# A change to a kernel

A Trainium2 kernel in Tile. Each change is traced through the code before it is run; then its result is given, and at the end why.

## The inputs

From the reference program:

~~~python
D_MODEL = 1024
BATCH = 1
SEQ = 256
DEPTH = 2
BRANCH_WIDTH = D_MODEL // 2
N_BRANCHES = 4
ATT_HEADS = 8
ATT_KV_HEADS = 2
ATT_HEAD_DIM = BRANCH_WIDTH // ATT_HEADS
ROT_DIM = ATT_HEAD_DIM // 4
ROPE_THETA = 500000.0
IDX_HEADS = 4
IDX_HEAD_DIM = 64
INDEX_TOPK = 256
Q_BLOCK = 128
RWKV_HEAD = 64
RWKV_HEADS = BRANCH_WIDTH // RWKV_HEAD
RWKV_DECAY_LORA = 32
RWKV_A_LORA = 32
RWKV_GATE_LORA = 96
RWKV_GN_EPS = 64e-5
POOL_WINDOWS = (2, 4, 8, 16)
POOL_GROUPS = len(POOL_WINDOWS)
POOL_GROUP_DIM = BRANCH_WIDTH // POOL_GROUPS
RET_HEADS = 8
RET_KEY_DIM = BRANCH_WIDTH // 2 // RET_HEADS
RET_VALUE_DIM = BRANCH_WIDTH // RET_HEADS
RET_CHUNK = 128
RET_THETA = 10000.0
RET_GN_EPS = 1e-6
D_FF = 4 * D_MODEL
NORM_EPS = 1e-5
A_COLS = (ATT_HEADS * ATT_HEAD_DIM, ATT_KV_HEADS * ATT_HEAD_DIM, ATT_KV_HEADS * ATT_HEAD_DIM,
          IDX_HEADS * IDX_HEAD_DIM, IDX_HEAD_DIM, IDX_HEADS)
C_COLS = (BRANCH_WIDTH,)
N_A = sum(A_COLS)
N_B = sum(B_COLS)
N_C = sum(C_COLS)
def setup_inputs(seed=0):
    out = dict(first_inputs(seed))
    for name, value in second_inputs(seed + 1).items():
        if name != "x":
            out[name + "_2"] = value
    return out
def setup_inputs(seed=0):
    import zlib
    import numpy as np
    out = dict(_drawn_inputs(seed))
    spreads = {}
    factors = {'rwkv_w2': 2.946,
     'rwkv_a0': 2.865,
     'rwkv_k_k': 2.706,
     'norm_mix_2': 6.007,
     'norm_ffn_2': 4.68,
     'gdn_a_log_2': 3.624,
     'gdn_o_norm_2': 8.0,
     'mla_q_norm_2': 8.0,
     'mla_kv_norm_2': 8.0,
     'final_norm_2': 2.958}
    for name, (base, spread) in spreads.items():
        noise = np.random.default_rng([zlib.crc32(name.encode()), seed]).standard_normal(out[name].shape)
        drawn = base * np.exp(spread * noise) if base else spread * noise
        out[name] = jnp.asarray(drawn.astype(out[name].dtype))
    for name, factor in factors.items():
        out[name] = (out[name] * factor).astype(out[name].dtype)
    return out
~~~

## The kernel

This version passes the check below. Parts that the changes do not touch are left out, as marked.

~~~python
import math
from contextlib import ExitStack
import numpy as np
import concourse.bacc as _bacc
import concourse.bass as bass
import concourse.tile as tile
from concourse import mybir
from concourse.bass_utils import run_bass_kernel_spmd
import concourse._compat as _compat
def _quiet(*args, **kwargs):
    pass
_compat.warn_once_per_call_stack = _quiet
_compat.log.warn_once_per_call_stack = _quiet
try:
    bass.log.warn_once_per_call_stack = _quiet
except Exception:
    pass
F = mybir.dt.float32
R = mybir.dt.float32r
I32 = mybir.dt.int32
U32 = mybir.dt.uint32
U8 = mybir.dt.uint8
AF = mybir.ActivationFunctionType
OP = mybir.AluOpType
AX = mybir.AxisListType
PSUM = bass.MemoryType.PSUM
P = 128
S = 256
D = 1024
W = 512
KAPPA = math.exp(-0.5)
MAGIC = 12582912.0
NEG = -1e30
def chunks_f(w):
    k, n = w.shape
    return w.reshape(k // P, P, n // P, P).transpose(2, 1, 0, 3)
def chunks_t(w):
    k, n = w.shape
    return w.reshape(2, 4, P, n // 256, 256).transpose(3, 0, 2, 1, 4).reshape(-1, P, 4, 256)
def chunks_r(w):
    k, n = w.shape
    return w.reshape(k // P, P, n)
def cols(v):
    return v.reshape(-1, P).T
def inv_freqs():
    f = np.float32
    a = f(500000.0) ** (-np.arange(0, 16, 2, dtype=f) / f(16))
    r = f(1.0) / (f(10000.0) ** np.linspace(0.0, 1.0, 16, dtype=f))
    b = f(10000.0) ** (-np.arange(0, 128, 2, dtype=f) / f(128))
    c = f(10000.0) ** (-np.arange(0, 64, 2, dtype=f) / f(64))
    return [x.astype(f) for x in (a, r, b, c)]
def constants():
# ... lines 53 to 78 left out
    freq = np.tile(np.concatenate(inv_freqs())[None, :], (P, 1))
    iota = np.tile(p[None, :], (P, 1))
# ... lines 81 to 86 left out
    for j in range(7):
        b = 1 << j
        bt, bs = p[:, None] // b, p[None, :] // b
        lev.append((bt % 2 == 1) & (bs == bt - 1))
    masks = np.concatenate([m4.reshape(P, -1), np.stack(lev, 1).reshape(P, -1)], 1).astype(np.float32)
    def flat(d):
        offs, arrs, o = {}, [], 0
        for k, v in d.items():
            v = v.reshape(P, -1)
            offs[k] = (o, v.shape[1])
            o += v.shape[1]
            arrs.append(v)
        return offs, np.ascontiguousarray(np.concatenate(arrs, 1).astype(np.float32))
    return flat(parts), flat(late), masks
(COFF, CARR), (LOFF, LARR), MARR = constants()
MERGE = (2, 3, 0, 1)
def _lay(names):
    o, out = 0, {}
    for n, w in names:
        out[n] = (o, w)
        o += w
    out["_n"] = o
    return out
PV1 = _lay([("an", 8), ("mu", 12), ("mu1", 1), ("mu2", 1), ("w0", 4), ("a0", 4), ("kk", 4), ("ka", 4), ("rk", 4),
            ("lng", 4), ("lnb", 4), ("ps", 4), ("gn", 4), ("gb", 32), ("mn", 8)])
PV2 = _lay([("nm", 8), ("nf", 8), ("mb", 48), ("gd", 2), ("cv", 48), ("on", 1), ("qn", 4), ("kn", 2)])
def pack(a):
    f = np.ascontiguousarray
    o = {}
    L = 2
# ... lines 117 to 131 left out
    for l in range(L):
# ... lines 133 to 136 left out
        mu2[:32, 0] = m(ad0, 32)
        pvs.append(np.concatenate([
            cols(a["attn_norm_g"][l]), cols(m(r0, 512)), cols(m(k0, 512)), cols(m(v0, 512)), mu1, mu2,
            cols(a["rwkv_w0"][l]), cols(a["rwkv_a0"][l]), cols(a["rwkv_k_k"][l]), cols(a["rwkv_k_a"][l]),
            cols(a["rwkv_r_k"][l]), cols(a["rwkv_ln_g"][l]), cols(a["rwkv_ln_b"][l]), cols(a["pool_scale"][l]),
            cols(a["ret_gn_g"][l]), cols(a["gate_b"][l].reshape(-1)), cols(a["mlp_norm_g"][l])], 1))
        sm = np.zeros((P, 1536), np.float32)
# ... lines 144 to 146 left out
        sm[:, 1024:] = a["pool_w"][l].transpose(1, 0, 2).reshape(P, 512)
        sms.append(sm)
    o["pv1"] = f(np.stack(pvs))
    o["sm1"] = f(np.stack(sms))
# ... lines 151 to 185 left out
    o["fin2"] = f(a["final_norm_2"].reshape(1, D))
    pv = []
    for l in range(L):
        d = {"nm": cols(a["norm_mix_2"][l]), "nf": cols(a["norm_ffn_2"][l]), "mb": cols(a["mod_b_2"][l])}
# ... lines 190 to 196 left out
        d["kn"] = cols(a["mla_kv_norm_2"][0])
        pv.append(np.concatenate([d[k] for k in PV2 if k != "_n"], 1))
    o["pv2"] = f(np.stack(pv))
    return o
class K:
    def __init__(s, ctx, tc, I, O, upto):
        s.ctx, s.tc, s.nc, s.I, s.O, s.upto = ctx, tc, tc.nc, I, O, upto
        s.n = 0
        s.dbg = {}
        s.xs_alloc = s.nt_alloc = None
    def pool(s, name, bufs=1, space=None, ctx=None):
        kw = dict(space=space) if space is not None else {}
        return (ctx or s.ctx).enter_context(s.tc.tile_pool(name=name, bufs=bufs, **kw))
    def t(s, pool, shape, dt=F, tag="t", bufs=None):
        s.n += 1
        kw = dict(bufs=bufs) if bufs is not None else {}
        return pool.tile(shape, dt, tag=tag, name=f"{tag}_{s.n}", **kw)
    def mm(s, shape=(P, 512)):
        return s.t(s.pmm, list(shape), F, "mm")
    def sm(s, shape=(P, 512)):
        return s.t(s.psm, list(shape), F, "sm")
    def load_w(s, src, shape):
        nc = s.nc
        n = 1
        for k in shape:
            n *= k
        raw = s.t(s.ring, [P, 1024], F, "raw", bufs=s.RAW)[:, :n]
        hi = s.t(s.ring, [P, 1024], R, "hi", bufs=s.HI)[:, :n]
        lo = s.t(s.ring, [P, 1024], R, "lo", bufs=s.HI)[:, :n]
        nc.sync.dma_start(raw, src)
        nc.scalar.copy(hi, raw)
        nc.vector.tensor_tensor(lo, raw, hi.bitcast(F), op=OP.subtract)
        v = lambda x: x.rearrange("p (a b) -> p a b", b=shape[-1]) if len(shape) == 2 else \
            x.rearrange("p (a b c) -> p a b c", b=shape[1], c=shape[2])
        return v(hi), v(lo)
    def mm3(s, out, lh, ll, rh, rl, start, stop):
        m = s.nc.tensor.matmul
        m(out, lh, rh, start=start, stop=False)
        m(out, lh, rl, start=False, stop=False)
        m(out, ll, rh, start=False, stop=stop)
    def split(s, hi, lo, src, eng=None):
        s.nc.scalar.copy(hi, src)
        s.nc.vector.tensor_tensor(lo, src, hi.bitcast(F), op=OP.subtract)
    def rsqrt(s, out, v, n, tmp):
        nc = s.nc
        nc.scalar.activation(out, v, AF.Ln)
        nc.scalar.activation(out, out, AF.Exp, scale=-0.5)
        nc.vector.tensor_tensor(tmp, out, out, op=OP.mult)
        nc.vector.tensor_tensor(tmp, tmp, v, op=OP.mult)
        nc.vector.tensor_scalar(tmp, tmp, -0.5, 1.5, op0=OP.mult, op1=OP.add)
        nc.vector.tensor_tensor(out, out, tmp, op=OP.mult)
    def setup(s):
        nc, I = s.nc, s.I
        s.RAW, s.HI = 4, 3
        s.pst = s.pool("pst")
        s.ring = s.pool("ring")
        s.pmm = s.pool("pmm", 4, PSUM)
        s.psm = s.pool("psm", 4, PSUM)
        s.x = s.t(s.pst, [P, 2, D], F, "x")
        nc.sync.dma_start(s.x, I["x"].rearrange("(t p) d -> p t d", p=P))
        cst = s.t(s.pst, [P, CARR.shape[1]], F, "cst")
        nc.sync.dma_start(cst, I["cst"])
        s.msk = s.t(s.pst, [P, MARR.shape[1]], U8, "msk")
        for i in range(2):
            mf = s.t(s.ring, [P, 1024], F, "raw", bufs=s.RAW)[:, :704]
            nc.sync.dma_start(mf, I["msk"][:, i * 704:(i + 1) * 704])
            nc.vector.tensor_copy(s.msk[:, i * 704:(i + 1) * 704], mf)
        s.c = {k: cst[:, o:o + n] for k, (o, n) in COFF.items()}
        s.ident = s.c["ident"]
        s.sel8 = s.c["sel8"].rearrange("p (b h) -> p b h", b=4)
        s.selg = s.c["selg"].rearrange("p (b h) -> p b h", b=8)
        s.selt8 = s.c["selt8"].rearrange("p (b h) -> p b h", b=4)
        s.mask4 = s.msk[:, :512]
        s.mlev = s.msk[:, 512:].rearrange("p (l c) -> p l c", l=7)
        s.ones = s.t(s.pst, [P, 1], F, "ones")
        nc.vector.memset(s.ones, 1.0)
        s.eps = {}
        for i, v in enumerate((1e-5, 1e-6, 64e-5)):
            s.eps[v] = s.t(s.pst, [P, 1], F, f"eps{i}")
            nc.vector.memset(s.eps[v], v)
        nf = COFF["freq"][1]
        pos = s.t(s.pst, [P, 2, 2], I32, "pos")
        nc.sync.dma_start(pos, I["pos"])
        posf = s.t(s.pst, [P, 2, 2], F, "posf")
        nc.vector.tensor_copy(posf, pos)
        s.cos = s.t(s.pst, [P, 2, nf], F, "cos")
        s.sin = s.t(s.pst, [P, 2, nf], F, "sin")
        with s.tc.tile_pool(name="rope", bufs=1) as rp:
            ang = s.t(rp, [P, 2, nf], F, "ang")
            q = s.t(rp, [P, 2, nf], F, "q")
            for t in range(2):
                nc.vector.tensor_scalar(ang[:, t, :24], s.c["freq"][:, :24], posf[:, 0, t:t + 1], None, op0=OP.mult)
                nc.vector.tensor_scalar(ang[:, t, 24:], s.c["freq"][:, 24:], posf[:, 1, t:t + 1], None, op0=OP.mult)
            c1 = 6.28125
            c2 = float(np.float32(2 * math.pi - c1) // np.float32(2.0 ** -22) * 2.0 ** -22)
            c2 = round((2 * math.pi - c1) * 2 ** 17) / 2.0 ** 17
            c3 = 2 * math.pi - c1 - c2
            nc.vector.tensor_scalar(q, ang, 1.0 / (2 * math.pi), MAGIC, op0=OP.mult, op1=OP.add)
            nc.vector.tensor_scalar(q, q, MAGIC, None, op0=OP.subtract)
            for c in (c1, c2, c3):
                nc.vector.scalar_tensor_tensor(ang, q, -c, ang, op0=OP.mult, op1=OP.add)
            lim = 3.1415925
            nc.vector.tensor_scalar(q, ang, lim, -lim, op0=OP.min, op1=OP.max)
            nc.scalar.activation(s.sin, q, AF.Sin)
            nc.vector.tensor_scalar(ang, ang, math.pi / 2, None, op0=OP.add)
            nc.vector.tensor_scalar(q, ang, math.pi, -2 * math.pi, op0=OP.is_gt, op1=OP.mult)
            nc.vector.tensor_tensor(ang, ang, q, op=OP.add)
            nc.vector.tensor_scalar(q, ang, lim, -lim, op0=OP.min, op1=OP.max)
            nc.scalar.activation(s.cos, q, AF.Sin)
    def rstd(s, pool, x, eps):
        nc = s.nc
        ss = s.t(pool, [P, 2], F, "ss", bufs=2)
        tmp = s.t(pool, [P, 2], F, "rt", bufs=2)
        out = s.t(pool, [P, 2], F, "rs", bufs=2)
        for t in range(2):
            junk = s.xs_alloc() if s.xs_alloc else s.t(pool, [P, D], F, "o4", bufs=s.O4)
            nc.scalar.activation(junk, x[:, t, :], AF.Square, accum_out=ss[:, t:t + 1])
        nc.vector.tensor_scalar(ss, ss, 1.0 / D, eps, op0=OP.mult, op1=OP.add)
        s.rsqrt(out, ss, 2, tmp)
        return out
    def norm_T(s, pool, eps, scale, bias=None):
        nc = s.nc
        rs = s.rstd(pool, s.x, eps)
        hi = s.t(s.pst, [P, 8, S], R, "hT", bufs=1)
        lo = s.t(s.pst, [P, 8, S], R, "lT", bufs=1)
        xs = []
        for t in range(2):
            y = s.xs_alloc() if s.xs_alloc else s.t(pool, [P, D], F, "o4", bufs=s.O4)
            nc.vector.tensor_scalar(y, s.x[:, t, :], rs[:, t:t + 1], None, op0=OP.mult)
            xs.append(y)
        for k2 in range(4):
            ps = s.mm((P, 2, S))
            for j in range(2):
                for t in range(2):
                    k = 2 * k2 + j
                    nc.tensor.transpose(ps[:, j, t * P:(t + 1) * P], xs[t][:, k * P:(k + 1) * P], s.ident)
            for j in range(2):
                k = 2 * k2 + j
                if bias is None:
                    nc.scalar.activation(hi[:, k, :], ps[:, j, :], AF.Copy, scale=scale[:, k:k + 1])
                    nc.vector.scalar_tensor_tensor(lo[:, k, :], ps[:, j, :], scale[:, k:k + 1],
                                                   hi[:, k, :].bitcast(F), op0=OP.mult, op1=OP.subtract)
                else:
                    y = s.nt_alloc() if s.nt_alloc else s.t(pool, [P, S], F, "nt", bufs=2)
                    nc.vector.tensor_scalar(y, ps[:, j, :], scale[:, k:k + 1], bias[:, k:k + 1],
                                            op0=OP.mult, op1=OP.add)
                    s.split(hi[:, k, :], lo[:, k, :], y)
        return hi, lo
    def proj_f(s, out, w, h):
        for k in range(8):
            s.mm3(out, w[0][:, k, :], w[1][:, k, :], h[0][:, k, :], h[1][:, k, :], k == 0, k == 7)
    def proj_t(s, out, w, h, t):
        for k in range(8):
            a, b = w[k // 4]
            sl = slice(t * P, (t + 1) * P)
            s.mm3(out, h[0][:, k, sl], h[1][:, k, sl], a[:, k % 4, :], b[:, k % 4, :], k == 0, k == 7)
    def block1(s):
        nc, I = s.nc, s.I
        with ExitStack() as ctx:
            s.b1 = s.pool("b1", ctx=ctx)
            late = s.t(s.b1, [P, LARR.shape[1]], F, "late")
            nc.sync.dma_start(late, I["cst1"])
            s.l = {k: late[:, o:o + n] for k, (o, n) in LOFF.items()}
            for l in range(2):
                s.layer1(l)
                if s.upto == f"b1l{l}":
                    return
            s.final(s.b1, "fin1", 1e-5)
    def final(s, pool, name, eps):
        nc = s.nc
        fw = s.t(pool, [P, D], F, "o4", bufs=s.O4)
        src = s.I[name]
        nc.sync.dma_start(fw, bass.AP(tensor=src.tensor, offset=src.offset, ap=[[0, P], [1, D]]))
        rs = s.rstd(pool, s.x, eps)
        for t in range(2):
            nc.vector.scalar_tensor_tensor(s.x[:, t, :], s.x[:, t, :], rs[:, t:t + 1], fw, op0=OP.mult, op1=OP.mult)
    def pvs(s, l):
        pv = s.t(s.b1, [P, PV1["_n"]], F, "pv", bufs=2)
        s.nc.sync.dma_start(pv, s.I["pv1"][l])
        return {k: pv[:, v[0]:v[0] + v[1]] for k, v in PV1.items() if k != "_n"}
    def weave(s, *gens):
        live = [[g, w, 0.0] for g, w in gens]
        while live:
            live.sort(key=lambda e: e[2])
            e = live[0]
            try:
                next(e[0])
                e[2] += e[1]
            except StopIteration:
                live.remove(e)
    def layer1(s, l):
        nc, I, b1 = s.nc, s.I, s.b1
        v = s.pvs(l)
        sm = s.t(b1, [P, 1536], F, "smw", bufs=1)
        nc.sync.dma_start(sm, I["sm1"][l])
        s.h = s.norm_T(b1, 1e-5, v["an"])
        s.wf, s.wt = I["wf"][l], I["wt"][l]
        s.lora(v, sm)
        s.mg = s.t(b1, [P, 8, S], F, "mg", bufs=1)
        o_b = s.o_pair()
        s.weave((s.rwkv(v, sm, o_b), s.SHARE[0]), (s.others(l, v, sm), s.SHARE[1]))
        for _ in s.merge(l, v, 3, o_b):
            pass
        items = []
        for i in range(2):
            mh = s.t(b1, [P, 4, S], R, "o4", bufs=s.O4)
            ml = s.t(b1, [P, 4, S], R, "o4", bufs=s.O4)
            for k in range(0, 4, 2):
                s.split(mh[:, k:k + 2, :], ml[:, k:k + 2, :], s.mg[:, 4 * i + k:4 * i + k + 2, :])
            items += [(mh[:, k, :], ml[:, k, :], I["wo"][l][4 * i + k]) for k in range(4)]
        s.rows_out(items)
        s.mlp(l, v)
    SHARE = (1.0, 4.0)
    def others(s, l, v, sm):
        for n, f in enumerate((lambda o: s.poolb(v, sm, o), lambda o: s.ret(v, o), s.dsa)):
            o = s.o_pair()
            yield from f(o)
            yield from s.merge(l, v, n, o)
    def f_chunk(s, i):
        return s.load_w(s.wf[i].rearrange("p a b -> p (a b)"), (8, P))
    def f_pair(s, i):
        ps = s.mm((P, 2, S))
        for j in range(2):
            s.proj_f(ps[:, j, :], s.f_chunk(i + j), s.h)
        return ps
    def t_cols(s, i):
        w = [s.load_w(s.wt[2 * i + j].rearrange("p a b -> p (a b)"), (4, 256)) for j in range(2)]
        out = []
        for t in range(2):
            ps = s.mm((P, 256))
            s.proj_t(ps, w, s.h, t)
            out.append(ps)
        return out
    def acc4(s):
        return [[s.sm() for n in range(2)] for t in range(2)]
    def rows_step(s, acc, ah, al, w, start, stop):
        for t in range(2):
            for n in range(2):
                s.mm3(acc[t][n], ah[:, t * P:(t + 1) * P], al[:, t * P:(t + 1) * P],
                      w[0][:, n * 512:(n + 1) * 512], w[1][:, n * 512:(n + 1) * 512], start, stop)
    def add_acc(s, acc, g=None, pool=None):
        nc = s.nc
        for t in range(2):
            for n in range(2):
                xs = s.x[:, t, n * 512:(n + 1) * 512]
                if g is None:
                    nc.vector.tensor_tensor(xs, xs, acc[t][n], op=OP.add)
                else:
                    y = s.t(pool, [P, 512], F, "o2", bufs=s.O2)
                    nc.vector.tensor_tensor(y, acc[t][n], g[:, n * 512:(n + 1) * 512], op=OP.mult)
                    nc.gpsimd.tensor_tensor(xs, xs, y, op=OP.add)
    def rows_out(s, items, g=None, pool=None):
        acc = s.acc4()
        n = len(items)
        for i, (ah, al, src) in enumerate(items):
            w = s.load_w(src, (1, 1024))
            s.rows_step(acc, ah, al, (w[0][:, 0, :], w[1][:, 0, :]), i == 0, i == n - 1)
        s.add_acc(acc, g, pool)
    def mlp(s, l, v):
        nc, I, b1 = s.nc, s.I, s.b1
        h = s.norm_T(b1, 1e-5, v["mn"])
        acc = s.acc4()
        q = []
        def down():
            j, ah, al = q.pop(0)
            for i in range(2):
                k = 2 * j + i
                w = s.load_w(I["dn"][l][k], (1, 1024))
                s.rows_step(acc, ah[:, i, :], al[:, i, :], (w[0][:, 0, :], w[1][:, 0, :]), k == 0, k == 31)
        for j in range(16):
            ps = s.mm((P, 2, S))
            for i in range(2):
                w = s.load_w(I["up"][l][2 * j + i].rearrange("p a b -> p (a b)"), (8, P))
                s.proj_f(ps[:, i, :], w, h)
            r = s.t(b1, [P, 2, S], F, "gate", bufs=s.GATE)
            ah = s.t(b1, [P, 2, S], R, "o2", bufs=s.O2)
            al = s.t(b1, [P, 2, S], R, "sq", bufs=s.SQ)
            nc.scalar.activation(r, ps, AF.Relu)
            nc.vector.tensor_tensor(r, r, ps, op=OP.mult)
            s.split(ah, al, r)
            q.append((j, ah, al))
            if j >= 1:
                down()
        while q:
            down()
        s.add_acc(acc)
    def merge(s, l, v, n, o):
        nc, b1 = s.nc, s.b1
        oh, ol = o
        br = MERGE[n]
        for half in range(2):
            g = []
            for i in range(2 * half, 2 * half + 2):
                ps = s.f_pair(22 + n * 8 + 2 * i)
                gt = s.t(b1, [P, 2, S], F, "gate", bufs=s.GATE)
                for j in range(2):
                    b = br * 8 + 2 * i + j
                    nc.scalar.activation(gt[:, j, :], ps[:, j, :], AF.Identity, bias=v["gb"][:, b:b + 1])
                g.append(gt)
                yield
            for gt in g:
                nc.scalar.activation(gt, gt, AF.Sigmoid)
            for i, gt in zip(range(2 * half, 2 * half + 2), g):
                w = s.load_w(s.I["wb"][l][br][i].rearrange("p a b c -> p (a b c)"), (2, 4, P))
                ps = s.mm((P, 2, S))
                for j in range(2):
                    for k in range(4):
                        s.mm3(ps[:, j, :], w[0][:, j, k, :], w[1][:, j, k, :], oh[:, k, :], ol[:, k, :],
                              k == 0, k == 3)
                m = s.mg[:, 2 * i:2 * i + 2, :]
                if n == 0:
                    nc.vector.tensor_tensor(m, gt, ps, op=OP.mult)
                else:
                    nc.vector.tensor_tensor(gt, gt, ps, op=OP.mult)
                    nc.gpsimd.tensor_tensor(m, m, gt, op=OP.add)
                yield
    def o_pair(s):
        return (s.t(s.b1, [P, 4, S], R, "oh", bufs=s.OB), s.t(s.b1, [P, 4, S], R, "ol", bufs=s.OB))
    OB, O4, O2, RA, SQ, GATE, UM = 2, 5, 4, 14, 6, 3, 1
    def o4(s, shape):
        return s.t(s.b1, [P] + list(shape), F, "o4", bufs=s.O4)
    def o2(s, shape):
        return s.t(s.b1, [P] + list(shape), F, "o2", bufs=s.O2)
    def ra(s, shape=(S,)):
        return s.t(s.b1, [P] + list(shape), F, "ra", bufs=s.RA)
    def poolb(s, v, sm, o):
        nc = s.nc
        oh, ol = o
        pad = 16
        w = pad + S
        pc = s.o4((4, w))
        nc.gpsimd.memset(pc[:, :, :pad], 0.0)
        for i in range(2):
            nc.scalar.copy(pc[:, 2 * i:2 * i + 2, pad:], s.f_pair(14 + 2 * i))
            yield
        p16 = s.l["pool16"].rearrange("p (g t) -> p g t", g=4)
        y = s.o4((4, w))
        nc.gpsimd.memset(y[:, :, :pad], 0.0)
        nc.gpsimd.tensor_tensor(y[:, :, 1:], pc[:, :, 1:], pc[:, :, :w - 1], op=OP.add)
        res = s.o4((4, S))
        z = s.o4((3, w))
        for g in range(4):
            sh = 1 << (g + 1)
            nc.vector.scalar_tensor_tensor(res[:, g, 16:], y[:, g, pad + 16:], 1.0 / sh, pc[:, g, pad + 16:],
                                           op0=OP.mult, op1=OP.subtract)
            nc.vector.tensor_tensor(res[:, g, :16], y[:, g, pad:pad + 16], p16[:, g, :], op=OP.mult)
            nc.vector.tensor_tensor(res[:, g, :16], res[:, g, :16], pc[:, g, pad:pad + 16], op=OP.subtract)
            if g < 3:
                m = 3 - g
                nc.gpsimd.tensor_copy(z[:, :m, :], y[:, g + 1:, :])
                nc.gpsimd.tensor_tensor(y[:, g + 1:, sh:], z[:, :m, sh:], z[:, :m, :w - sh], op=OP.add)
            yield
        pw = sm[:, 1024:].rearrange("p (g c) -> p g c", g=4)
        for i in range(2):
            ps = s.sm((P, 2, S))
            for j in range(2):
                g = 2 * i + j
                nc.tensor.matmul(ps[:, j, :], pw[:, g, :], res[:, g, :], start=True, stop=True)
            for j in range(2):
                g = 2 * i + j
                nc.scalar.activation(oh[:, g, :], ps[:, j, :], AF.Copy, scale=v["ps"][:, g:g + 1])
                nc.vector.scalar_tensor_tensor(ol[:, g, :], ps[:, j, :], v["ps"][:, g:g + 1], oh[:, g, :].bitcast(F),
                                               op0=OP.mult, op1=OP.subtract)
            yield
# ... lines 561 to 575 left out
    def dsa(s, o):
        nc, b1 = s.nc, s.b1
        oh, ol = o
        qk = [s.o4((16, 64)) for t in range(2)]
        vat = s.t(b1, [P, 2, 128], F, "vat", bufs=1)
        wi = s.wi
# ... lines 582 to 591 left out
        for t in range(2):
# ... lines 593 to 595 left out
            yield
        qkT = [s.o4((4, S)) for _ in range(2)]
        blk = lambda k: qkT[k // 4][:, k % 4, :]
        for k2 in range(4):
# ... lines 600 to 607 left out
        for t in range(2):
            nk = (t + 1) * P
            q = slice(t * P, (t + 1) * P)
            acc = None
            for e in range(2):
                ps = s.sm((P, 2, S))
# ... lines 614 to 616 left out
                for b in range(2):
                    hh = 2 * b + e
                    y = s.t(b1, [P, S], F, "ix", bufs=3)
                    nc.vector.tensor_scalar(y[:, :nk], ps[:, b, :nk], 0.0, wi[:, t, 64 + hh:65 + hh],
                                            op0=OP.max, op1=OP.mult)
                    if acc is None:
                        acc = y
                    else:
                        nc.gpsimd.tensor_tensor(acc[:, :nk], acc[:, :nk], y[:, :nk], op=OP.add)
            yield
            nc.vector.scalar_tensor_tensor(acc[:, nk - P:nk], cbd, 3e8, acc[:, nk - P:nk], op0=OP.mult, op1=OP.add)
            m8 = s.t(b1, [P, 8], F, "m8", bufs=2)
            for r in range(8):
                nc.vector.max(m8, acc[:, :nk])
                nc.vector.match_replace(acc[:, :nk], m8, acc[:, :nk], -3.4e38)
                if r % 2:
                    yield
            nc.vector.tensor_scalar(acc[:, :nk], acc[:, :nk], -3.35e38, NEG, op0=OP.is_gt, op1=OP.mult)
            nc.vector.tensor_tensor(acc[:, nk - P:nk], acc[:, nk - P:nk], cbd, op=OP.add)
            for g in range(2):
                p = s.o4((4, S))
                rows = slice(g * 64, g * 64 + 64)
                per = 512 // nk
                for b0 in range(0, 4, per):
# ... lines 641 to 643 left out
                    for b in range(per):
                        nc.vector.scalar_tensor_tensor(p[:, b0 + b, :nk], ps[:, b, :], 0.125, acc[:, :nk],
                                                       op0=OP.mult, op1=OP.add)
                yield
                s.softmax(b1, p, 4, nk)
                yield
                yield from s.attend(p, 4, t, [vat[:, kt, g * 64:g * 64 + 64] for kt in range(2)],
                                    oh[g * 64:g * 64 + 64, :, q], ol[g * 64:g * 64 + 64, :, q], s.o2,
                                    slice(g * 64, g * 64 + 64))
    def attend1(s, p, H, t, vs, oh, ol, alloc):
        nc = s.nc
        pT = []
        for kt in range(t + 1):
# ... lines 657 to 660 left out
            nc.scalar.copy(y, ps)
            pT.append(y)
            yield
        ps = s.sm((P, H, P))
# ... lines 665 to 668 left out
        nc.vector.tensor_tensor(ol, ps, oh.bitcast(F), op=OP.subtract)
        yield
    def attend(s, p, H, t, vs, oh, ol, alloc, rows):
        nc = s.nc
        pT = []
        for kt in range(t + 1):
# ... lines 675 to 678 left out
            nc.scalar.copy(y, ps)
            pT.append(y)
            yield
        ps = s.sm((P, H, P))
# ... lines 683 to 686 left out
        nc.vector.tensor_tensor(ol, ps[rows], oh.bitcast(F), op=OP.subtract)
        yield
    def softmax(s, pool, p, H, nk, scale=1.0):
        nc = s.nc
        mx = s.t(pool, [P, 8], F, "mx", bufs=2)
        sm = s.t(pool, [P, 8], F, "sx", bufs=2)
        nc.vector.tensor_reduce(mx[:, :H], p[:, :, :nk], axis=AX.X, op=OP.max)
        nc.vector.tensor_scalar(mx[:, :H], mx[:, :H], -scale, None, op0=OP.mult)
        for b in range(H):
            nc.scalar.activation(p[:, b, :nk], p[:, b, :nk], AF.Exp, bias=mx[:, b:b + 1], scale=scale,
                                 accum_out=sm[:, b:b + 1])
        nc.vector.reciprocal(sm[:, :H], sm[:, :H])
        for b in range(H):
            nc.vector.tensor_scalar(p[:, b, :nk], p[:, b, :nk], sm[:, b:b + 1], None, op0=OP.mult)
    def ret(s, v, o_out):
        nc, b1 = s.nc, s.b1
        oh, ol = o_out
        rqk = s.o4((2, 16, 32))
        rv = s.o4((2, 512))
        fl = lambda a: a.rearrange("p h d -> p (h d)")
        for i in range(4):
# ... lines 708 to 715 left out
        yield
        qkT = s.o4((4, S))
        for k2 in range(2):
            ps = s.sm((P, 2, S))
# ... lines 720 to 730 left out
        ps = s.sm((P, 2, 64))
# ... lines 732 to 768 left out
        sg = s.o4((4, S))
# ... lines 770 to 786 left out
        ps = s.sm((P, n, S))
        for j in range(n):
            nc.tensor.matmul(ps[:, j, :], s.c["bd64"], y[:, j, :], start=True, stop=True)
        nc.vector.tensor_tensor(y, y, ps, op=OP.subtract)
# ... lines 791 to 793 left out
        ps = s.sm((P, n, S))
        for j in range(n):
            nc.tensor.matmul(ps[:, j, :], s.selt8[:2 * n, j, :], rs, start=True, stop=True)
        nc.vector.tensor_tensor(y, y, ps, op=OP.mult)
    def head_sum(s, n, sq):
        ps = s.sm((2 * n, S))
        for j in range(n):
            s.nc.tensor.matmul(ps, s.sel8[:, j, :2 * n], sq[:, j, :], start=j == 0, stop=j == n - 1)
        return ps
    def head_rsqrt(s, pool, n, sq, scale, eps, floor=None):
        nc = s.nc
        ps = s.head_sum(n, sq)
        rs = s.t(pool, [2 * n, S], F, "h8", bufs=2)
        tm = s.t(pool, [2 * n, S], F, "h8t", bufs=1)
        vv = s.t(pool, [2 * n, S], F, "h8v", bufs=1)
        if floor is not None:
            nc.vector.tensor_scalar(vv, ps, floor, None, op0=OP.max)
        else:
            nc.vector.tensor_scalar(vv, ps, scale, eps, op0=OP.mult, op1=OP.add)
        s.rsqrt(rs, vv, S, tm)
        return rs
    def lora(s, v, sm):
        nc, b1 = s.nc, s.b1
        TT = nc.vector.tensor_tensor
        STT = nc.vector.scalar_tensor_tensor
# ... lines 819 to 822 left out
        ps = s.f_pair(0)
# ... lines 824 to 826 left out
        ps = s.sm((P, 2, P))
# ... lines 828 to 836 left out
        nc.scalar.activation(d1[96:, :], d1[96:, :], AF.Tanh)
        nc.scalar.activation(d1[:96, :], d1[:96, :], AF.Sigmoid)
        s.d1, s.d2 = d1, d2
    def rwkv(s, v, sm, o):
        for b in range(4):
            yield from s.rwkv_block(b, v, sm, o)
    def rwkv_block(s, B, v, sm, o):
        nc, b1 = s.nc, s.b1
        oh, ol = o
        TT = nc.vector.tensor_tensor
        STT = nc.vector.scalar_tensor_tensor
        TS = nc.vector.tensor_scalar
        ACT = nc.scalar.activation
# ... lines 850 to 852 left out
        raw = s.t(b1, [P, 3, 1 + S], F, "raw3", bufs=1)
# ... lines 854 to 856 left out
        yield
        ps = s.mm((P, S))
        s.proj_f(ps, s.f_chunk(i0 + 2), s.h)
        nc.scalar.copy(raw[:, 2, 1:], ps)
        yield
        mix = []
        for i in range(3):
# ... lines 864 to 866 left out
            STT(m, m, v["mu"][:, 4 * i + B:4 * i + B + 1], b, op0=OP.mult, op1=OP.add)
            mix.append(m)
        r, k, vv = mix
        yield
        sg, a = ra(), ra()
        ps = s.sm((P, S))
        nc.tensor.matmul(ps, sm[96:, B * P:(B + 1) * P], d1[96:, :], start=True, stop=True, tile_position=(96, 0))
        ACT(sg, ps, AF.Sigmoid, bias=vc("w0"))
        ps = s.sm((P, S))
        nc.tensor.matmul(ps, sm[:32, 512 + B * P:512 + (B + 1) * P], d2, start=True, stop=True)
        ACT(a, ps, AF.Sigmoid, bias=vc("a0"))
        yield
        kk, sq = ra(), ra((1, S))
# ... lines 880 to 882 left out
        ps = s.sm((P, S))
        nc.tensor.matmul(ps, s.selt8[:2, 0, :], rs, start=True, stop=True)
        TT(kk, kk, ps, op=OP.mult)
# ... lines 886 to 888 left out
        for c in range(2):
            cc = slice(c * P, (c + 1) * P)
            nc.vector.tensor_tensor_scan(x[:, cc], ones, sg[:, cc], 0.0, op0=OP.mult, op1=OP.add)
        ch = lambda z: z.rearrange("p (c t) -> p c t", c=2)
        hs = s.t(b1, [P, 2], F, "hs", bufs=2)
# ... lines 894 to 900 left out
        xm = ra()
        nc.gpsimd.tensor_tensor(xm, x, sg, op=OP.subtract)
        e1, e2, e3 = ra(), ra(), ra()
        ACT(e3, x, AF.Exp, scale=-KAPPA)
# ... lines 905 to 920 left out
        ps = s.head_sum(1, rk)
        b2 = s.t(b1, [2, S], F, "b2", bufs=1)
        nc.scalar.copy(b2, ps)
        ps = s.sm((P, S))
        nc.tensor.matmul(ps, s.selt8[:2, 0, :], b2, start=True, stop=True)
        bonus = ra()
        TT(bonus, vv, ps, op=OP.mult)
        yield
        tokm = []
        for src in (nB, Kh, vv):
# ... lines 931 to 934 left out
            nc.scalar.copy(y, ps)
            tokm.append(y)
            yield
        nBt, Kt, Vt = tokm
        um = s.t(b1, [P, 4, 4, P], F, "um", bufs=s.UM)
# ... lines 940 to 951 left out
        box = []
        yield from s.tri_inverse(b1, [um[:, u, 0, :] for u in range(4)], box)
        xt = box[0]
        m1 = None
        yt = ra((1, S))
        for c in range(2):
# ... lines 958 to 969 left out
            U = s.t(b1, [P, 2, 64], F, "rhs", bufs=4)
# ... lines 971 to 991 left out
        ps = s.sm((P, S))
# ... lines 993 to 996 left out
        TT(y, y, ps, op=OP.mult)
        s.split(oh[:, B, :], ol[:, B, :], y)
        yield
    def tri_inverse(s, pool, nLT, box):
        nc = s.nc
        n = len(nLT)
        idb = s.ident[:, None, :].to_broadcast([P, n, P])
        def sq(tag="sq"):
            return s.t(pool, [P, 4, P], F, tag, bufs=s.SQ)
        x = xt = None
        for lev in range(7):
            iy = sq()
            nc.gpsimd.tensor_copy(iy[:, :n, :], idb)
            ps = s.sm((P, 4, P))
            for u in range(n):
                nc.tensor.matmul(ps[:, u, :], nLT[u], s.ident if lev == 0 else x[:, u, :], start=True, stop=True)
            nc.vector.copy_predicated(iy[:, :n, :], s.mlev[:, lev, :][:, None, :].to_broadcast([P, n, P]), ps[:, :n, :])
            if lev > 0 and lev < 6:
                ps = s.sm((P, 4, P))
                for u in range(n):
                    nc.tensor.matmul(ps[:, u, :], xt[:, u, :], iy[:, u, :], start=True, stop=True)
                xn = sq()
                nc.scalar.copy(xn[:, :n, :], ps[:, :n, :])
            ps = s.sm((P, 4, P))
            for u in range(n):
                if lev == 0:
                    nc.tensor.transpose(ps[:, u, :], iy[:, u, :], s.ident)
                else:
                    nc.tensor.matmul(ps[:, u, :], iy[:, u, :], xt[:, u, :], start=True, stop=True)
            xtn = sq()
            nc.vector.tensor_copy(xtn[:, :n, :], ps[:, :n, :])
            x, xt = (iy if lev == 0 else (xn if lev < 6 else None)), xtn
            yield
        box.append(xt)
    def block2(s):
        nc, I = s.nc, s.I
        s.cond = s.t(s.pst, [P, 8], F, "cond")
        nc.sync.dma_start(s.cond, I["c"])
        sg = s.t(s.pst, [P, 8], F, "csg")
        nc.scalar.activation(sg, s.cond, AF.Sigmoid)
        nc.vector.tensor_tensor(s.cond, s.cond, sg, op=OP.mult)
        s.pv2, s.mod = [], []
        s.O4 = 3
        for l in range(2):
            pv = s.t(s.pst, [P, PV2["_n"]], F, f"pv2_{l}")
            nc.sync.dma_start(pv, I["pv2"][l])
            s.pv2.append({k: pv[:, v[0]:v[0] + v[1]] for k, v in PV2.items() if k != "_n"})
        for l in range(2):
            with ExitStack() as ctx:
                s.b1 = b = s.pool(f"mix{l}", ctx=ctx)
                for _ in s.modulate(l):
                    pass
                sc, sh, g = s.mod_cols(b, l, 0)
                s.h = s.norm_T(b, 1e-6, sc, sh)
                o = (s.t(b, [P, 8, S], R, "ohh", bufs=1), s.t(b, [P, 8, S], R, "oll", bufs=1))
                if l == 0:
                    s.hybrid(o)
                    src = I["hyo"]
                else:
                    s.mla(o)
                    src = I["mlo"]
                gr = s.row_of(s.t(b, [P, D], F, "o4", bufs=s.O4), g)
                s.rows_out([(o[0][:, k, :], o[1][:, k, :], src[k]) for k in range(8)], gr, b)
            if s.upto == f"b2l{l}_mix":
                return
            with ExitStack() as ctx:
                s.peer(s.pool(f"peer{l}", ctx=ctx), l)
            if s.upto == f"b2l{l}":
                return
        with ExitStack() as ctx:
            s.final(s.pool("fin", ctx=ctx), "fin2", 1e-6)
    def modulate(s, l):
        nc = s.nc
        m = s.t(s.pst, [P, 48], F, f"mod{l}")
        s.mod.append(m)
        for j in range(6):
            acc = s.t(s.b1, [P, D], F, "o4", bufs=s.O4)
            for k in range(8):
                raw = s.t(s.ring, [P, 1024], F, "raw", bufs=s.RAW)
                nc.sync.dma_start(raw, s.I["modw"][l][j][k])
                if k == 0:
                    nc.vector.tensor_scalar(acc, raw, s.cond[:, k:k + 1], None, op0=OP.mult)
                else:
                    nc.vector.scalar_tensor_tensor(acc, raw, s.cond[:, k:k + 1], acc, op0=OP.mult, op1=OP.add)
                yield
            ps = s.sm((P, 8))
            for k in range(8):
                nc.tensor.matmul(ps[:, k:k + 1], acc[:, k * P:(k + 1) * P], s.ones, start=True, stop=True)
            mb = s.pv2[l]["mb"][:, j * 8:(j + 1) * 8]
            nc.vector.tensor_tensor(m[:, j * 8:(j + 1) * 8], ps, mb, op=OP.add)
            yield
    def mod_cols(s, pool, l, half):
        m = s.mod[l]
        sh, sc, g = (m[:, (3 * half + i) * 8:(3 * half + i + 1) * 8] for i in range(3))
        y = s.t(pool, [P, 8], F, "mcol", bufs=2)
        s.nc.vector.scalar_tensor_tensor(y, sc, 1.0, s.pv2[l]["nf" if half else "nm"], op0=OP.add, op1=OP.mult)
        return y, sh, g
    def row_of(s, row, col):
        nc = s.nc
        for i in range(2):
            ps = s.mm((P, 4, P))
            for j in range(4):
                c = col[:, 4 * i + j:4 * i + j + 1]
                nc.tensor.matmul(ps[:, j, :], c.to_broadcast([P, P]), s.ident, start=True, stop=True)
            nc.scalar.copy(row[:, i * 512:(i + 1) * 512], ps.rearrange("p j c -> p (j c)"))
        return row
    def hybrid(s, o):
        s.wf, s.wt = s.I["hyf"], s.I["hyt"]
        s.weave((s.gdn(o), 1.0), (s.moba(o), 1.0))
    def gdn(s, o):
        nc, b1 = s.nc, s.b1
        TT = nc.vector.tensor_tensor
        STT = nc.vector.scalar_tensor_tensor
        TS = nc.vector.tensor_scalar
        ACT = nc.scalar.activation
        v = s.pv2[0]
        t1 = lambda tag, shape, bufs: s.t(b1, [P] + list(shape), F, tag, bufs=bufs)
        ps = s.mm((P, S))
        s.proj_f(ps, s.f_chunk(0), s.h)
        bg = s.t(b1, [64, S], F, "bg")
        ab = s.t(b1, [64, S], F, "ab")
        gc = s.t(b1, [64, S], F, "gc")
        r4 = slice(32, 36)
        ACT(bg[0:4], ps[0:4], AF.Sigmoid)
        TS(bg[r4], ps[r4], v["gd"][r4, 1:2], None, op0=OP.add)
        ACT(ab[r4], bg[r4], AF.Abs)
# ... lines 1123 to 1141 left out
        ps = s.sm((P, 2, 4))
# ... lines 1143 to 1148 left out
        for b in range(0, 12, 2):
# ... lines 1150 to 1152 left out
            for j in range(2):
# ... lines 1154 to 1156 left out
                for i in range(1, 4):
                    STT(z, raw[:, j, i:i + S], w(i), z, op0=OP.mult, op1=OP.add)
            sg = t1("sil", (2, S), 2)
            ACT(sg, y[:, b:b + 2, :], AF.Sigmoid)
            nc.gpsimd.tensor_tensor(y[:, b:b + 2, :], y[:, b:b + 2, :], sg, op=OP.mult)
            yield
        zs = t1("zs", (4, S), 1)
        for b in range(0, 4, 2):
            ps = s.f_pair(13 + b)
            ACT(zs[:, b:b + 2, :], ps, AF.Sigmoid)
            TT(zs[:, b:b + 2, :], zs[:, b:b + 2, :], ps, op=OP.mult)
            yield
        ps = s.sm((8, S))
# ... lines 1170 to 1184 left out
        of = t1("of", (4, S), 1)
        for hp in range(2):
# ... lines 1187 to 1237 left out
            box = []
            yield from s.tri_inverse(b1, [um[:, u // 2, u % 2, 0, :] for u in range(4)], box)
            xt = box[0]
            ps = s.sm((P, 2, P))
# ... lines 1242 to 1269 left out
        ps = s.sm((8, S))
# ... lines 1271 to 1287 left out
    def moba(s, o):
        nc, b1 = s.nc, s.b1
# ... lines 1290 to 1294 left out
        T = []
        for i in range(2):
# ... lines 1297 to 1300 left out
            for k2 in range(2):
# ... lines 1302 to 1306 left out
                yield
            T.append(y)
        qT, kT = T
        for t in range(2):
# ... lines 1311 to 1322 left out
            q = slice(t * P, (t + 1) * P)
            yield from s.attend1(p, 4, t, lambda b, kt: qkv[2][:, kt, b, :], o[0][:, 4:8, q], o[1][:, 4:8, q], s.o2)
    def causal(s, p, ps, nk, scale):
        nc = s.nc
        n = p.shape[1]
        if nk > P:
            nc.scalar.mul(p[:, :, :nk - P], ps[:, :, :nk - P], scale)
        nc.vector.scalar_tensor_tensor(p[:, :, nk - P:], ps[:, :, nk - P:], scale,
                                       s.c["cbd"][:, None, :].to_broadcast([P, n, P]), op0=OP.mult, op1=OP.add)
    def mla(s, o):
        nc, I, b1 = s.nc, s.I, s.b1
# ... lines 1334 to 1350 left out
        ps = s.sm((P, S))
# ... lines 1352 to 1385 left out
        for i in range(4):
            w = s.load_w(I["uqn"][i].rearrange("p a b c -> p (a b c)"), (2, 4, P))
            ps = s.mm((P, 2, S))
            for j in range(2):
                for k in range(4):
                    s.mm3(ps[:, j, :], w[0][:, j, k, :], w[1][:, j, k, :], qh[:, k, :], ql[:, k, :], k == 0, k == 3)
            nc.scalar.copy(qn[:, 2 * i:2 * i + 2, :], ps)
        for i in range(2):
            w = s.load_w(I["ukn"][i].rearrange("p a b c -> p (a b c)"), (4, 2, P))
            for j2 in range(2):
                ps = s.mm((P, 2, S))
                for jj in range(2):
                    j = 2 * j2 + jj
# ... lines 1399 to 1403 left out
        for i in range(2):
            w = s.load_w(I["uqr"][i].rearrange("p a b -> p (a b)"), (4, 256))
            for t in range(2):
                ps = s.mm((P, 256))
                sl = slice(t * P, (t + 1) * P)
                for k in range(4):
# ... lines 1410 to 1423 left out
        for i in range(2):
            w = s.load_w(I["ukv"][i].rearrange("p a b -> p (a b)"), (2, 512))
            for t in range(2):
                ps = s.mm()
                sl = slice(t * P, (t + 1) * P)
                for k in range(2):
# ... lines 1430 to 1432 left out
        def heads(t, e):
# ... lines 1434 to 1447 left out
            yield
            yield from s.attend1(p, 4, t, lambda b, kt: val[:, kt, 2 * b + e, :], o[0][:, e:e + 7:2, q],
                                 o[1][:, e:e + 7:2, q], s.o2)
        s.weave((heads(0, 0), 1.0), (heads(0, 1), 1.0))
        s.weave((heads(1, 0), 1.0), (heads(1, 1), 1.0))
    def peer(s, pool, l):
        nc, I = s.nc, s.I
        TT = nc.vector.tensor_tensor
        TS = nc.vector.tensor_scalar
        ACT = nc.scalar.activation
# ... lines 1458 to 1474 left out
        s.b1 = pool
# ... lines 1476 to 1482 left out
        def select():
# ... lines 1484 to 1489 left out
            for hf in range(2):
                sk = s.t(s.ring, [P, 1024], F, "raw", bufs=s.RAW)
                nc.sync.dma_start(sk, I["sk"][l][hf].rearrange("p a b -> p (a b)"))
                for t in range(2):
                    for b0 in range(0, 8, 4):
# ... lines 1495 to 1501 left out
            for t in range(2):
# ... lines 1503 to 1541 left out
                for z in range(2):
# ... lines 1543 to 1553 left out
                    nc.vector.tensor_reduce(af, eq, axis=AX.X, op=OP.add)
                    outs.append(af)
                    yield
                ps = s.sm((P, 3, P))
# ... lines 1558 to 1563 left out
        def up():
            src = I["pu"][l]
            for b in range(0, P, 2):
                ps = s.mm((P, 2, S))
                for j in range(2):
                    w = s.load_w(src[b + j].rearrange("p a b -> p (a b)"), (8, P))
                    s.proj_f(ps[:, j, :], w, s.h)
                ACT(av[:, b // 2].rearrange("p t j -> p j t"), ps, AF.Gelu)
                yield
        gs = select()
        for _ in range(8):
            next(gs)
        s.weave((gs, 1.0), (up(), 1.5))
        b2 = s.t(s.pst, [P, 4, 4, P], F, "hT", bufs=1)
        lt = s.t(s.pst, [P, 2048], F, "lT", bufs=1)
        b1 = lt[:, :1536].rearrange("p (n t c) -> p n t c", n=3, t=4)
        NB = 8
# ... lines 1581 to 1588 left out
        for n in range(S // 4):
            sl = slice(4 * n, 4 * n + 4)
            if 4 * n % NB == 0:
# ... lines 1592 to 1595 left out
                TT(w8[:, z], w8[:, z], col(wT[:, gs], 8), op=OP.mult)
            o2, o1 = b2[:, n % 4], b1[:, n % 3]
            for j in range(3):
                ACT(o2[:, j, :], it, AF.Abs, bias=i2T[:, 4 * n + j:4 * n + j + 1], scale=-1.0)
# ... lines 1600 to 1602 left out
            sh = [P, 4, 16, 8]
            nc.gpsimd.tensor_tensor(o1.rearrange("p t (a b) -> p t a b", a=16), a16[:, z, q, :, None].to_broadcast(sh),
                                    w8[:, z, q, None, :].to_broadcast(sh), op=OP.mult)
            ps = s.mm((P, 4, P))
            for j in range(4):
                nc.tensor.matmul(ps[:, j, :], o2[:, j, :], o1[:, j, :], start=True, stop=True)
            a = av[:, :, sl, :]
            TT(a, a, ps.rearrange("p t (b j) -> p b t j", j=2), op=OP.mult)
        ah = s.t(s.pst, [P, 4, 2, S], R, "hT", bufs=1)
        al = s.t(s.pst, [P, 4, 2, S], R, "lT", bufs=1)
        acc = s.acc4()
        for b in range(0, P, 2):
            q = (b // 2) % 4
            s.split(ah[:, q], al[:, q], av[:, b // 2].rearrange("p t j -> p j t"))
            for j in range(2):
                w = s.load_w(I["pw"][l][b + j], (1, 1024))
                s.rows_step(acc, ah[:, q, j, :], al[:, q, j, :], (w[0][:, 0, :], w[1][:, 0, :]),
                            b + j == 0, b + j == P - 1)
        gr = s.row_of(flat[:, :D], g)
        ptr[0] = 4 * D
        for t in range(2):
            for n in range(2):
                xs = s.x[:, t, n * 512:(n + 1) * 512]
                y = arena((512,))
                TT(y, acc[t][n], gr[:, n * 512:(n + 1) * 512], op=OP.mult)
                nc.gpsimd.tensor_tensor(xs, xs, y, op=OP.add)
def body(tc, I, O, upto="all"):
    with ExitStack() as ctx:
        k = K(ctx, tc, I, O, upto)
        k.setup()
        if not upto.startswith("b2") or True:
            k.block1()
        if not upto.startswith("b1"):
            k.block2()
        for t in range(2):
            tc.nc.sync.dma_start(O["out"][t * P:(t + 1) * P, :], k.x[:, t, :])
def build(upto="all", shapes=None):
    nc = _bacc.Bacc("TRN2", target_bir_lowering=False, num_devices=1)
    I = {}
    for n, a in shapes.items():
        I[n] = nc.dram_tensor(n, a.shape, mybir.dt.from_np(a.dtype), kind="ExternalInput").ap()
    O = {"out": nc.dram_tensor("out", (S, D), F, kind="ExternalOutput").ap()}
    with tile.TileContext(nc) as tc:
        body(tc, I, O, upto)
    nc.finalize()
    return nc
def kernel(**inputs):
    a = {k: np.asarray(v) for k, v in inputs.items()}
    arrays = pack(a)
    nc = build("all", arrays)
    res = run_bass_kernel_spmd(nc, [arrays], core_ids=[0])
    return res.results[0]["out"].reshape(1, S, D)
~~~

## The check

Each version is built for the chip and then run in the instruction-level simulator with its race detector on. The run must end, and the outputs must be finite and agree with the reference within bounds. A version can fail by a data race, a semaphore race, a deadlock, NaN or inf, wrong values, a read of memory that it has not written, or a refusal by the build. The simulator fills memory that was never written with NaN and refuses most reads of bytes that still belong to an earlier tile. Tile gives a tile its slot at its first write; tiles of one tag take their slots in the order in which the code first writes them, while other ready work may be reordered; a deadlock over slots is found when the kernel is built. The race detector takes semaphore waits and drains, with what follows from them, as order. Queue order serves between TensorE's matmuls and transposes, except in the row-tile case below; on another engine it does not order a compute instruction's write after an earlier compute instruction's read, whatever the distance. It also counts as data races, when nothing orders them, two engines on one PSUM bank and 32-partition quadrant, reads included; two matmuls from different row tiles of one tiling mode into one bank and quadrant; and two Pool instructions in which different Q7 cores both read or both write the same 16 partitions, the cores being counted from each operand's start partition. A wait on an engine's compute instruction covers its earlier compute instructions. Most reads of SBUF or PSUM bytes last written under another tensor's name are refused, padding included.

## Change 1, to the kernel above

~~~diff
--- before.py
+++ after.py
@@ -303,6 +303,18 @@
             nc.vector.tensor_tensor(ang, ang, q, op=OP.add)
             nc.vector.tensor_scalar(q, ang, lim, -lim, op0=OP.min, op1=OP.max)
             nc.scalar.activation(s.cos, q, AF.Sin)
+    def setup2(s):
+        nc, I = s.nc, s.I
+        s.cond = s.t(s.pst, [P, 8], F, "cond")
+        nc.sync.dma_start(s.cond, I["c"])
+        sg = s.t(s.pst, [P, 8], F, "csg")
+        nc.scalar.activation(sg, s.cond, AF.Sigmoid)
+        nc.vector.tensor_tensor(s.cond, s.cond, sg, op=OP.mult)
+        s.pv2, s.mod = [], []
+        for l in range(2):
+            pv = s.t(s.pst, [P, PV2["_n"]], F, f"pv2_{l}")
+            nc.sync.dma_start(pv, I["pv2"][l])
+            s.pv2.append({k: pv[:, v[0]:v[0] + v[1]] for k, v in PV2.items() if k != "_n"})
     def rstd(s, pool, x, eps):
         nc = s.nc
         ss = s.t(pool, [P, 2], F, "ss", bufs=2)
@@ -405,7 +417,7 @@
                 s.split(mh[:, k:k + 2, :], ml[:, k:k + 2, :], s.mg[:, 4 * i + k:4 * i + k + 2, :])
             items += [(mh[:, k, :], ml[:, k, :], I["wo"][l][4 * i + k]) for k in range(4)]
         s.rows_out(items)
-        s.mlp(l, v)
+        s.weave((s.mlp(l, v), 1.0), (s.modulate(l), 1.1))
     SHARE = (1.0, 4.0)
     def others(s, l, v, sm):
         for n, f in enumerate((lambda o: s.poolb(v, sm, o), lambda o: s.ret(v, o), s.dsa)):
@@ -463,11 +475,13 @@
                 k = 2 * j + i
                 w = s.load_w(I["dn"][l][k], (1, 1024))
                 s.rows_step(acc, ah[:, i, :], al[:, i, :], (w[0][:, 0, :], w[1][:, 0, :]), k == 0, k == 31)
+                yield
         for j in range(16):
             ps = s.mm((P, 2, S))
             for i in range(2):
                 w = s.load_w(I["up"][l][2 * j + i].rearrange("p a b -> p (a b)"), (8, P))
                 s.proj_f(ps[:, i, :], w, h)
+                yield
             r = s.t(b1, [P, 2, S], F, "gate", bufs=s.GATE)
             ah = s.t(b1, [P, 2, S], R, "o2", bufs=s.O2)
             al = s.t(b1, [P, 2, S], R, "sq", bufs=s.SQ)
@@ -476,9 +490,9 @@
             s.split(ah, al, r)
             q.append((j, ah, al))
             if j >= 1:
-                down()
+                yield from down()
         while q:
-            down()
+            yield from down()
         s.add_acc(acc)
     def merge(s, l, v, n, o):
         nc, b1 = s.nc, s.b1
@@ -1030,22 +1044,10 @@
         box.append(xt)
     def block2(s):
         nc, I = s.nc, s.I
-        s.cond = s.t(s.pst, [P, 8], F, "cond")
-        nc.sync.dma_start(s.cond, I["c"])
-        sg = s.t(s.pst, [P, 8], F, "csg")
-        nc.scalar.activation(sg, s.cond, AF.Sigmoid)
-        nc.vector.tensor_tensor(s.cond, s.cond, sg, op=OP.mult)
-        s.pv2, s.mod = [], []
         s.O4 = 3
-        for l in range(2):
-            pv = s.t(s.pst, [P, PV2["_n"]], F, f"pv2_{l}")
-            nc.sync.dma_start(pv, I["pv2"][l])
-            s.pv2.append({k: pv[:, v[0]:v[0] + v[1]] for k, v in PV2.items() if k != "_n"})
         for l in range(2):
             with ExitStack() as ctx:
                 s.b1 = b = s.pool(f"mix{l}", ctx=ctx)
-                for _ in s.modulate(l):
-                    pass
                 sc, sh, g = s.mod_cols(b, l, 0)
                 s.h = s.norm_T(b, 1e-6, sc, sh)
                 o = (s.t(b, [P, 8, S], R, "ohh", bufs=1), s.t(b, [P, 8, S], R, "oll", bufs=1))
@@ -1069,8 +1071,9 @@
         nc = s.nc
         m = s.t(s.pst, [P, 48], F, f"mod{l}")
         s.mod.append(m)
+        both = s.t(s.b1, [P, 2, D], F, "mg", bufs=1)
         for j in range(6):
-            acc = s.t(s.b1, [P, D], F, "o4", bufs=s.O4)
+            acc = both[:, j % 2]
             for k in range(8):
                 raw = s.t(s.ring, [P, 1024], F, "raw", bufs=s.RAW)
                 nc.sync.dma_start(raw, s.I["modw"][l][j][k])
@@ -1630,8 +1633,8 @@
     with ExitStack() as ctx:
         k = K(ctx, tc, I, O, upto)
         k.setup()
-        if not upto.startswith("b2") or True:
-            k.block1()
+        k.setup2()
+        k.block1()
         if not upto.startswith("b1"):
             k.block2()
         for t in range(2):
~~~

### Trace

1. The diff, hunk by hunk.
 - `setup2` is new: `cond`, `csg`, `pv2_0`, `pv2_1` in `pst`, two kinds of DMA, a Sigmoid, a multiply, and the lists `s.pv2`, `s.mod`.
 - `layer1`: `s.mlp(l, v)` becomes a weave of `s.mlp` at 1.0 with `s.modulate(l)` at 1.1.
 - `mlp`: a yield after each `rows_step`, a yield after each `proj_f`, and `yield from down()` in two places. Tags `mm`, `sm`, `raw`, `hi`, `lo`, `gate`, `o2`, `sq`.
 - `block2`: the moved setup and the `modulate` loop are removed.
 - `modulate`: a tile `both` [P, 2, D] under tag `mg`, bufs=1, in `s.b1`; `acc = both[:, j % 2]` replaces an `o4` tile.
 - `body`: `setup2()` is called, and `block1()` is unconditional.

2. Names and first writers. `modulate(l)` reads `s.cond`, `s.pv2[l]["mb"]`, `s.ones`, `s.mod`. `body` runs `setup()`, which writes `ones`, then `setup2()`, which writes `cond` by DMA and multiply and `pv2_l` by DMA, before `block1()`. `s.mod` gets `mod0` in layer 0 and `mod1` in layer 1, so `mod_cols(b, l, 0)` in `block2` indexes both correctly. `s.b1` is the block 1 pool during `layer1`. Every name has a writer first.

3. Space. `cond` and `csg` are 32 bytes each, and PV2 has 8+8+48+2+48+1+4+2 = 121 columns, 484 bytes per layer. These tiles already belonged to `pst`, as did `mod0` and `mod1` at 192 bytes each. Even if they newly overlap block 1, growth is about 1.4 KiB. `both` is 2*1024*4 = 8192 bytes, exactly the size of `s.mg` [P, 8, 256] F, so tag `mg` does not grow. The total cannot be formed, since several tags lie in omitted code.

4. Does `both` collide with `s.mg`? The last readers of `s.mg` are the `s.split(mh..., ml..., s.mg[...])` lines before `rows_out`, and the weave starts after `rows_out`. The first write of `both` therefore waits for those splits, which depend on nothing later. In layer 1 the new `s.mg` is first written in `merge` with n == 0, after the last read of layer 0's `both` by the ones-matmuls. Tag `mg` by itself is ordered soundly, provided those matmuls can run.

5. Generator form. `mlp` now contains yields and is driven only by `weave`. `down` contains a yield and both callers use `yield from`, so nothing is silently skipped. The start flag is `k == 0` and the stop flag `k == 31`, unchanged. Arithmetic in `modulate` is also unchanged: `acc` is [P, 1024], and the slices `acc[:, k * P:(k + 1) * P]` are [P, 128] stationary operands against `ones`.

6. PSUM slots. `s.pmm = s.pool("pmm", 4, PSUM)` and `s.psm = s.pool("psm", 4, PSUM)` fill all eight banks. `mlp` runs `acc = s.acc4()`, which is four `s.sm()` tiles, each [P, 512] F and one bank: all four slots of tag `sm`. They are read only in `s.add_acc(acc)` after the last `down()`. `modulate` has the unchanged line `ps = s.sm((P, 8))`, a fifth tile of the same tag. Is it first written before or after the four accumulators?

7. Weave run by hand. The mlp's n-th `next` starts at time n-1, and modulate's n-th at 1.1(n-1).
 - mlp nexts 1 to 4 bring the up-projections of j=0 and j=1. Next 5 finishes the j=1 activation and enters `down()`, where `rows_step` with k=0 writes all four acc tiles, at time 4.
 - modulate nexts 1 to 8 fold k=0..7 of j=0. Next 9 starts at 8.8 and issues the first `nc.tensor.matmul(ps[:, k:k + 1], ...)`.
 - The accumulators are thus written first in code order and hold all four `sm` slots. The tile `ps` of j=0 needs one of them released, and that release is after `add_acc`.

8. Could the scheduler just delay this `ps` until mlp is done? Other ready work may be reordered, so the blocked TensorE instructions do not by themselves stop mlp. The remaining dependencies of modulate decide. With j=0, `both[:, 0]` is held for the blocked matmuls. With j=1, `both[:, 1]` can be accumulated; its own `ps` also waits behind the first.
 At j=2, `acc = both[:, 0]` again. The k=0 line `nc.vector.tensor_scalar(acc, raw, s.cond[...])` overwrites bytes that the j=0 matmuls have yet to read. This write-after-read must wait for those matmuls, hence for an `sm` slot.

9. The ring then closes the circle. Tag `raw` has `s.RAW` = 4 slots, shared by `load_w` and `modulate`. The j=2 folds are modulate nexts 19 to 26, starting at times 19.8, 20.9, 22.0, 23.1 and so on. Each first writes a `raw` tile by DMA, and its only reader is a vector operation that waits as in step 8; folds k=1..3 wait on fold k=0 through `acc`. Each such tile keeps its slot.
 Between them, mlp loads numbered about 21 to 24 take raw tiles, and these drain while slots remain. After four stuck tiles (j=2, k=0..3) all four `raw` slots are held. First writes of a tag follow code order, so later weight loads cannot step in front of them.

10. What mlp still needs at that point. It has 16*2 up loads plus 32 down loads, 64 in all, and only about 24 have passed when modulate's 22nd next is traced. Some 40 loads of tag `raw` remain, among them the down weight with `k == 31`. `add_acc` reads acc only after that matmul. The circle is: j=0 `ps` waits for an acc release; acc release waits for mlp's last `rows_step`; that waits for a `raw` slot; the `raw` slots wait for the j=2 vector folds; those wait for the j=0 matmuls, which wait for `ps`.
 The second half of `both` only moves the block from j=1 to j=2. Modulate has 54 yields ending near time 59, so it does not finish before the circle forms.

11. Remaining places. `mm` tiles are used only by mlp here and are released by its activation and multiply. `norm_T` at the start of mlp uses `mm` and `o4`, with no `sm`. The removed loop in `block2` ran `modulate` when no accumulators were live, so its `sm` tile had free slots; that condition is lost. The Trainium skill's page "PSUM — Partial Sum Buffer" gives 8 banks per partition, so pools of 4 and 4 leave no spare bank. Race order for the added folds would come from tile dependencies, and no unordered pair shows up in the printed lines.

12. Weighing. Names, shapes, tag `mg` and engine legality close. The slot cycle depends only on printed constants (4 `sm` slots, 4 `raw` slots, weights 1.0 and 1.1), and arises already in layer 0. It holds on every schedule that respects first-write order within a tag. The forecast is a deadlock over slots, found while the kernel is being built.

Verdict before the run: it deadlocks (chance of passing: 3 in 100).

### Result

The version deadlocked.

~~~text
DeadlockException: Deadlock detected!
Tile raw3_1427_7577 (needed by I-7578, InstMemset from kernel.py::868) is waiting for a slot of tag 'raw3' of pool 'b1' (bufs=1); all of that tag's slots are held by raw3_1292_6994.
Tile um_1494_7924 (needed by I-7925, InstMemset from kernel.py::954) is waiting for a slot of tag 'um' of pool 'b1' (bufs=1); all of that tag's slots are held by um_1359_7317.
Tile sm_998_5261 (needed by I-5262, InstMatmult from kernel.py::1087) is waiting for a slot of tag 'sm' of pool 'psm' (bufs=4); all of that tag's slots are held by sm_945_4973, sm_946_4974, sm_947_4975, sm_948_4976.
Tile raw_1073_5715 (needed by I-5718, InstDMACopy from kernel.py::226) is waiting for a slot of tag 'raw' of pool 'ring' (bufs=4); all of that tag's slots are held by raw_1050_5592, raw_1057_5620, raw_1065_5672, raw_1069_5705.
If the tiles on a line above must be live at the same time, raise bufs= for their tag or give some of them another tag.
  line 1655, in kernel: nc = build("all", arrays)
  line 1648, in build: with tile.TileContext(nc) as tc:
~~~

## Why change 1 failed

Another version passed the same check. Against the failing version:

~~~diff
--- before.py
+++ after.py
@@ -1082,7 +1082,7 @@
                 else:
                     nc.vector.scalar_tensor_tensor(acc, raw, s.cond[:, k:k + 1], acc, op0=OP.mult, op1=OP.add)
                 yield
-            ps = s.sm((P, 8))
+            ps = s.mm((P, 8))
             for k in range(8):
                 nc.tensor.matmul(ps[:, k:k + 1], acc[:, k * P:(k + 1) * P], s.ones, start=True, stop=True)
             mb = s.pv2[l]["mb"][:, j * 8:(j + 1) * 8]
~~~

`mlp` takes `acc = s.acc4()`, four tiles of tag `sm` in a pool of 4, and frees them only in `s.add_acc(acc)` after its last load. `modulate`, now woven in, takes a fifth in `ps = s.sm((P, 8))`.

Counting the `s.n` names through the weave gives `sm_945` to `sm_948` for the accumulators and `sm_998` for the `ps` of j=0, as the message prints. Its matmuls cannot run, so `both[:, 0]` stays unread and the j=2 fold `tensor_scalar(acc, raw, ...)` may not overwrite it. The raw tiles of j=2, k=0..3 count out as `raw_1050`, `raw_1057`, `raw_1065`, `raw_1069`, the four holders. The waiter `raw_1073` is `mlp`'s load of `I["dn"]` for k=10. Without it `mlp` never reaches `add_acc`, which closes the circle. The waits on `raw3` and `um` are likely layer 1's `rwkv_block`, downstream.

The rule, from the message and Tile's bookkeeping: a tile needs a free slot of its tag at its first write.

The repair `ps = s.mm((P, 8))` uses the other pool, whose tiles `mlp` frees as each pair of projections is read. It cures the fault. In the original kernel the same `s.sm((P, 8))` was safe because `modulate` ran alone in `block2`, with no accumulators live.

On a chip. The build stops while the instructions are being ordered, so no program exists and nothing reaches a chip.

The trace in hindsight. The forecast was right, and by the true cause. Step 6 decided it, setting `acc4` against `ps = s.sm((P, 8))`; steps 8 to 10 carried it through `both` and `raw` to a closed circle. Recounted: the j=0 `ps` falls on modulate's ninth turn at 8.8, j=2 starts on the nineteenth at 19.8, and 24 of 64 loads precede the stuck one, leaving 40; the printed tile names fit each of these. The result settles that reordering could not save the build and that the circle forms in layer 0. The trace did not foresee the `raw3` and `um` waits, which the circle does not need.

To carry over. When a stage is woven into another that holds every slot of a PSUM tag until its end, check whether the added stage takes a tile of that tag, and whether its blocked work then holds slots of a ring that the first stage still needs.
